# A change to a kernel

A Trainium2 kernel in raw Bass. Each change is traced through the code before it is run; then its result is given, and at the end why.

## The inputs

From the reference program:

~~~python
D_MODEL = 1024
BATCH = 1
SEQ = 128
DEPTH = 2
DEC_BATCH = 1
DEC_SEQ = 128
PAST_LEN = 128
GRID_W = 64
N_MIXERS = 2
N_ATTN_LAYERS = (DEPTH + N_MIXERS - 1) // N_MIXERS
N_CONV_LAYERS = DEPTH // N_MIXERS
N_HEADS = 8
HEAD_DIM = 64
V_DIM = 2 * HEAD_DIM
ROPE_THETA = 10000.0
Q_BLOCK = 128
CONV_WIDTH = 31
N_EXPERTS = 16
N_GROUPS = 4
EXPERTS_PER_GROUP = N_EXPERTS // N_GROUPS
TOP_K = 2
D_EXPERT = 512
EPS = 1e-6
kernel_name = 'hybrid_diffattn_conformer_moe_prefix_dit_step'
_drawn_inputs = setup_inputs
def setup_inputs(seed: int = 0) -> dict:
    key = jax.random.key(seed)
    ks = list(jax.random.split(key, 40))
    def nrm(i, shape, scale):
        return jax.random.normal(ks[i], shape, jnp.float32) * scale
    D = D_MODEL
    return {
        'x_prompt': nrm(0, (BATCH, SEQ, D), 1.0),
        'x_sample': nrm(1, (DEC_BATCH, DEC_SEQ, D), 1.0),
        'cache_k': nrm(2, (DEC_BATCH, N_ATTN_LAYERS, PAST_LEN, N_HEADS, 2 * HEAD_DIM), 1.0),
        'cache_v': nrm(3, (DEC_BATCH, N_ATTN_LAYERS, PAST_LEN, N_HEADS, V_DIM), 1.0),
        'c': nrm(4, (DEC_BATCH, D), 1.0),
        'c_ctx': nrm(5, (D,), 1.0),
        'norm1_g': 1.0 + nrm(6, (DEPTH, D), 0.02),
        'norm2_g': 1.0 + nrm(7, (DEPTH, D), 0.02),
        'ada_w': nrm(8, (DEPTH, D, 6 * D), 0.5 * D ** -0.5),
        'ada_b': nrm(9, (DEPTH, 6 * D), 0.01),
        'attn_w_qkv': nrm(10, (N_ATTN_LAYERS, D, 3 * D), D ** -0.5),
        'attn_w_o': nrm(11, (N_ATTN_LAYERS, D, D), D ** -0.5),
        'attn_lambda_q1': nrm(12, (N_ATTN_LAYERS, HEAD_DIM), 0.1),
        'attn_lambda_k1': nrm(13, (N_ATTN_LAYERS, HEAD_DIM), 0.1),
        'attn_lambda_q2': nrm(14, (N_ATTN_LAYERS, HEAD_DIM), 0.1),
        'attn_lambda_k2': nrm(15, (N_ATTN_LAYERS, HEAD_DIM), 0.1),
        'attn_subln_g': 1.0 + nrm(16, (N_ATTN_LAYERS, V_DIM), 0.02),
        'conv_w_pw1': nrm(17, (N_CONV_LAYERS, D, 2 * D), D ** -0.5),
        'conv_b_pw1': nrm(18, (N_CONV_LAYERS, 2 * D), 0.01),
        'conv_w_dw': nrm(19, (N_CONV_LAYERS, CONV_WIDTH, D), CONV_WIDTH ** -0.5),
        'conv_b_dw': nrm(20, (N_CONV_LAYERS, D), 0.01),
        'conv_ln_g': 1.0 + nrm(21, (N_CONV_LAYERS, D), 0.02),
        'conv_ln_b': nrm(22, (N_CONV_LAYERS, D), 0.01),
        'conv_w_pw2': nrm(23, (N_CONV_LAYERS, D, D), D ** -0.5),
        'conv_b_pw2': nrm(24, (N_CONV_LAYERS, D), 0.01),
        'router_w': nrm(25, (D, N_EXPERTS), D ** -0.5),
        'router_bias': nrm(26, (N_EXPERTS,), 0.01),
        'moe_w_gate': nrm(27, (DEPTH, N_EXPERTS, D, D_EXPERT), D ** -0.5),
        'moe_w_up': nrm(28, (DEPTH, N_EXPERTS, D, D_EXPERT), D ** -0.5),
        'moe_w_down': nrm(29, (DEPTH, N_EXPERTS, D_EXPERT, D), D_EXPERT ** -0.5),
        'final_norm_g': 1.0 + nrm(30, (D,), 0.02),
    }
def setup_inputs(seed=0):
    import zlib
    import numpy as np
    out = dict(_drawn_inputs(seed))
    spreads = {}
    factors = {'norm1_g': 2.8,
     'attn_lambda_q2': 8.396,
     'attn_subln_g': 3.379,
     'conv_b_pw1': 18.183,
     'conv_b_dw': 11.588,
     'conv_ln_g': 10.573,
     'conv_ln_b': 30.456,
     'conv_b_pw2': 8.0,
     'final_norm_g': 7.506,
     'cache_k': 8.0,
     'cache_v': 8.0}
    for name, (base, spread) in spreads.items():
        noise = np.random.default_rng([zlib.crc32(name.encode()), seed]).standard_normal(out[name].shape)
        drawn = base * np.exp(spread * noise) if base else spread * noise
        out[name] = jnp.asarray(drawn.astype(out[name].dtype))
    for name, factor in factors.items():
        out[name] = (out[name] * factor).astype(out[name].dtype)
    return out
~~~

## The kernel

This version passes the check below. Parts that the changes do not touch are left out, as marked.

~~~python
from contextlib import ExitStack
import numpy as np
import concourse.bass as bass
from concourse import mybir
F32 = mybir.dt.float32
F32R = mybir.dt.float32r
I32 = mybir.dt.int32
ALU = mybir.AluOpType
ACT = mybir.ActivationFunctionType
AX = mybir.AxisListType.X
P = 128
D = 1024
DC = D // P
T = 128
HT = T // 2
NH = 8
HD = 64
NE = 16
NG = 4
FE = 512
FC = FE // P
KW = 31
PAD = KW // 2
EPS = 1e-6
LAMBDA_INIT = 0.2
SLOTS = 64
CAP = 64
OVER = 3
FAR = 4096.0
BIG = 1e30
RING = 12
HI = 6
ADA_BLOCKS = 24
QKV_BLOCKS = 12
WO_BLOCKS = 4
PW1_BLOCKS = 8
PW2_BLOCKS = 4
MOE_BLOCKS = 96
MIX0_BLOCKS = ADA_BLOCKS + QKV_BLOCKS + WO_BLOCKS
MIX1_BLOCKS = ADA_BLOCKS + PW1_BLOCKS + PW2_BLOCKS
BASE_MIX = [0, MIX0_BLOCKS + MOE_BLOCKS]
BASE_MOE = [MIX0_BLOCKS, MIX0_BLOCKS + MOE_BLOCKS + MIX1_BLOCKS]
C_ID, C_ONE, C_TRI, C_SLOT, C_COS, C_SIN, C_PR4, C_PR16 = 0, 128, 256, 384, 512, 544, 576, 580
C_OVER = 596
C_FOLD = C_OVER + 64
C_ALL = C_FOLD + P
CONV_DVE = DC
OV_DVE, OV_PE = 18, 5
QK_ITEMS = [(2, 0, 0), (2, 0, 1), (1, 0, 0), (1, 0, 1), (0, 0, 0), (0, 0, 1),
            (0, 1, 0), (0, 1, 1), (1, 1, 0), (1, 1, 1)]
R_ADA = [0, 12]
R_G1 = [24, 26]
R_G2 = [28, 30]
R_FIN = 32
R_PW2 = 34
R_ALL = 36
V_BPW1, V_BDW, V_LNG, V_LNB, V_SUB, V_ALL = 0, 16, 24, 32, 40, 41
def constants():
    c = np.zeros((P, C_ALL), np.float32)
    c[:, C_ID:C_ID + P] = np.eye(P)
    c[:, C_ONE:C_ONE + P] = 1.0
    c[:, C_TRI:C_TRI + P] = np.triu(np.ones((P, P)), 1)
    slot = np.arange(P) % SLOTS
    c[:, C_SLOT:C_SLOT + P] = np.where(slot < CAP, slot, -1.0)
    c[:, C_OVER:C_OVER + SLOTS] = np.arange(SLOTS) + CAP
    for m in range(P):
        c[64 * (m // 64), C_FOLD + m] = c[64 * (m // 64) + 32, C_FOLD + m] = 1.0
    grid_w = 64
    rows = np.repeat(np.arange(T // grid_w, dtype=np.float32), grid_w)
    cols = np.tile(np.arange(grid_w, dtype=np.float32), T // grid_w)
    n_freq = HD // 4
    inv = (np.float32(10000.0) ** (-np.arange(n_freq, dtype=np.float32) / np.float32(n_freq))).astype(np.float32)
    ang = np.stack([rows[:, None] * inv, cols[:, None] * inv], axis=1).astype(np.float32)
    c[:, C_COS:C_COS + 32] = np.cos(ang).reshape(T, 32)
    c[:, C_SIN:C_SIN + 32] = np.sin(ang).reshape(T, 32)
    c[:, C_PR4:C_PR4 + NG] = np.arange(NG, 0, -1)
    c[:, C_PR16:C_PR16 + NE] = np.arange(NE, 0, -1)
    return c
def split_index(n):
    return n - sum(min(max(n - (BASE_MIX[k] + ADA_BLOCKS), 0), BASE_MOE[k] - BASE_MIX[k] - ADA_BLOCKS)
                   for k in range(2))
def expert_place(e, what):
    kind, half = "GDU".index(what[0]), int(what[1])
    if e == 0:
        return (0, None, 2)[kind] + half
    return 6 * e - 2 + (half if e == NE else 2 * kind + half)
def blocks_ahead(e):
    for step, what in ((e, "D1"), (e, "U0"), (e, "U1"), (e + 1, "G0"), (e + 1, "G1"), (e + 1, "D0")):
        exists = step <= NE and (step > 0 if what[0] == "D" else step < NE)
        yield expert_place(step, what) if exists else None
def trunk_kernel(nc, a, y_prompt, y_sample, new_k, new_v):
    ctx = ExitStack()
    with ctx:
        base = 16512
        place = [base]
        def at(name, off, shape, dt=F32):
            return nc.alloc_sbuf_tensor_at(name, shape, dt, offset=off)
        def take(n_bytes):
            off = place[0]
            place[0] += (n_bytes + 31) // 32 * 32
            return off
        def sb(name, shape, dt=F32):
            return at(name, take(4 * int(np.prod(shape[1:]))), shape, dt)
        ring = sb("ring", [P, RING, 4, 512])
        w_lo = [at(f"w_lo{k}", base + 8192 * k, [P, 4, 512], F32R) for k in range(RING)]
        split_at = take(HI * 8192)
        w_hi = at("w_hi", split_at, [P, HI, 4, 512], F32R)
        x = sb("x", [P, 2, D])
        h = sb("h", [P, 2, D])
        mod_at = take(6 * 4096)
        mod = at("mod", mod_at, [P, 6, D])
        hT_at = take(8192)
        hT = at("hT", hT_at, [P, DC, 2, T])
        hTm = at("hTm", hT_at, [P, DC, 2, P])
        moe_tmp = at("moe_tmp", hT_at, [P, 4, 512])
        condT = at("condT", hT_at, [P, DC, 4, 32], F32R)
        ada_part = at("ada_part", hT_at + 4096, [P, 2, 512])
        xs = at("xs", hT_at, [P, 2, DC, P], F32R)
        yh = at("yh", mod_at, [P, 2, 512], F32R)
        yl = at("yl", mod_at + 4096, [P, 2, 512], F32R)
        g_lo = at("g_lo", mod_at + 8192, [SLOTS, FE])
        g_sum = at("g_sum", mod_at + 10240, [SLOTS, FE])
        g_silu = at("g_silu", mod_at + 12288, [SLOTS, FE])
        u_lo = at("u_lo", mod_at + 14336, [SLOTS, FE])
        u_sum = at("u_sum", mod_at + 16384, [SLOTS, FE])
        act = at("act", mod_at + 18432, [P, FE])
        moe_at = take(2048 + 2048 + 2048)
        actT = at("actT", moe_at, [P, FC, P], F32R)
        selT = at("selT", moe_at + 2048, [P, 2, 2, P], F32R)
        p2 = at("p2", moe_at + 4096, [P, 2, 2, P])
        cache_v_sb = at("cache_v_sb", moe_at, [P, D])
        qkv = at("qkv", split_at, [P, 2, 3 * D])
        qT = at("qT", split_at + 24576, [P, NH, 2, T])
        kT = at("kT", split_at + 32768, [P, NH, 2, T])
        cache_k_sb = at("cache_k_sb", split_at + 40960, [P, D])
        ckT = at("ckT", split_at + 45056, [P, NH, T])
        probs = at("probs", split_at, [P, 2, 512])
        probsT = at("probsT", split_at + 12288, [P, 2, 2, P])
        rope_tmp = at("rope_tmp", split_at + 24576, [P, 2, 32, 2, 16])
        oT = at("oT", split_at + 24576, [P, NH, 2, P])
        o_sq = at("o_sq", split_at + 32768, [P, 2, D])
        u_pad = at("u_pad", split_at, [P, DC, 2, T + 2 * PAD])
        conv = at("conv", split_at + 10112, [P, DC, 2, T])
        conv_sq = at("conv_sq", split_at + 18304, [P, DC, 2, T])
        conv_act = at("conv_act", split_at + 26496, [P, DC, 2, 2, HT])
        mean = at("mean", split_at + 34688, [P, 2 * T])
        rstd_c = at("rstd_c", split_at + 35712, [P, 2 * T])
        sig = at("sig", split_at + 36736, [P, 2, 2 * T])
        wdw_rows = at("wdw_rows", split_at + 38784, [KW, D])
        over_w = at("over_w", split_at, [P, 6, 4, 512])
        over_p = at("over_p", moe_at, [P, 2, SLOTS])
        over_pT = at("over_pT", moe_at + 512, [SLOTS, 2, P])
# ... lines 153 to 179 left out
        bank = [ctx.enter_context(nc.psum_tensor(f"bank{i}", [P, 512], F32)) for i in range(8)]
        ACC, G, U, DN, X = bank[0:4], bank[4], bank[5], bank[6], bank[7]
        def sem(name):
            return ctx.enter_context(nc.semaphore(name))
        landed = [sem(f"landed{i}") for i in range(RING)]
        pe_used = sem("pe_used")
        hi_done, lo_done = sem("hi_done"), sem("lo_done")
        in_first, in_x, in_vec = sem("in_first"), sem("in_x"), sem("in_vec")
        in_cache_k, in_cache_v, in_wdw = sem("in_cache_k"), sem("in_cache_v"), sem("in_wdw")
# ... lines 189 to 204 left out
        sub_ms, sub_rms = sem("sub_ms"), sem("sub_rms")
        wdw_mm, wdw_ready, sig_done, u_done = sem("wdw_mm"), sem("wdw_ready"), sem("sig_done"), sem("u_done")
        pads_zero, conv_dve = sem("pads_zero"), sem("conv_dve")
        sum_mm, centred, squared, var_mm = sem("sum_mm"), sem("centred"), sem("squared"), sem("var_mm")
        var_ready, std_ready, scaled, conv_silu = (sem("var_ready"), sem("std_ready"), sem("scaled"),
                                                   sem("conv_silu"))
        logits_mm, scores_ready, assigned, pos_mm, routed = (
            sem("logits_mm"), sem("scores_ready"), sem("assigned"), sem("pos_mm"), sem("routed"))
        p2_built, gathered, xs_hi, xs_lo = sem("p2_built"), sem("gathered"), sem("xs_hi"), sem("xs_lo")
        g_low, g_folded = sem("g_low"), sem("g_folded")
        u_low, u_folded, silu_done = sem("u_low"), sem("u_folded"), sem("silu_done")
        sel_mm, sel_evac, act_done, actT_mm = sem("sel_mm"), sem("sel_evac"), sem("act_done"), sem("actT_mm")
        as_hi, as_lo = sem("as_hi"), sem("as_lo")
        yh_done, yl_done, scat = sem("yh_done"), sem("yl_done"), sem("scat")
        over = [{n: sem(f"over{k}_{n}") for n in ("w", "pe", "act", "dve")} for k in range(2)]
        fin_mm = sem("fin_mm")
        block = ctx.enter_context(nc.Block())
        def wait_block(eng, n, i=None):
            v = 16 * (n // RING + 1)
            eng.wait_ge(landed[n % RING], v if i is None else i * 16 + v)
        def high(sc, n, i=None):
            k = split_index(n)
            wait_block(sc, n, i)
            if k >= HI:
                sc.wait_ge(pe_used, lin(i, RING, block_before(k - HI) + 1))
            sc.activation(w_hi[:, k % HI, :, :], ring[:, n % RING, :, :], ACT.Copy).then_inc(hi_done, 1)
        def low(ve, n, i=None):
            k = split_index(n)
            ve.wait_ge(hi_done, lin(i, RING, k + 1))
            ve.tensor_tensor(w_lo[n % RING][:, :, :], ring[:, n % RING, :, :], w_hi[:, k % HI, :, :],
                             ALU.subtract).then_inc(lo_done, 1)
        def block_before(k):
            return next(n for n in range(BASE_MOE[1] + MOE_BLOCKS) if split_index(n + 1) == k + 1)
        def lin(i, per_i, const):
            return const if i is None else i * per_i + const
        def ada_block(layer, n):
            src = a["ada_w"][layer].rearrange("(p c) n -> p c n", c=DC)
            g, hf = n // 2, n % 2
            return src[:, 4 * hf:4 * hf + 4, g * 512:(g + 1) * 512]
        def qkv_block(n):
            src = a["attn_w_qkv"][0].rearrange("(p c) n -> p c n", c=DC)
            g, hf = n // 2, n % 2
            return src[:, 4 * hf:4 * hf + 4, g * 512:(g + 1) * 512]
        def wo_block(n):
            src = a["attn_w_o"][0].rearrange("(c p) n -> p c n", p=P)
            g, hf = n // 2, n % 2
            return src[:, 4 * hf:4 * hf + 4, g * 512:(g + 1) * 512]
        PW1_ORDER = [0, 2, 1, 3]
        def pw1_block(n):
            src = a["conv_w_pw1"][0].rearrange("(p c) n -> p c n", c=DC)
            g, hf = PW1_ORDER[n // 2], n % 2
            return src[:, 4 * hf:4 * hf + 4, g * 512:(g + 1) * 512]
        def pw2_block(n):
            src = a["conv_w_pw2"][0].rearrange("(c p) n -> p c n", p=P)
            g, hf = n // 2, n % 2
            return src[:, 4 * hf:4 * hf + 4, g * 512:(g + 1) * 512]
        def expert_block(layer, e, what):
            half = int(what[1])
            if what[0] == "D":
                src = a["moe_w_down"][layer, e].rearrange("(p c) n -> p c n", c=FC)
                return src[:, :, 512 * half:512 * half + 512]
            src = a["moe_w_gate" if what[0] == "G" else "moe_w_up"][layer, e].rearrange("(p c) f -> p c f", c=DC)
            return src[:, 4 * half:4 * half + 4, :]
        def mixed(dram, t, g):
            return dram[t * HT:(t + 1) * HT, :]
        xp, xl = a["x_prompt"][0], a["x_sample"][0]
        def evac_transposed(copy, ni, t, q):
            src = bank[2 * t + q][:, :]
            if ni % 2:
                return copy(hTm[:, 4 * q:4 * q + 4, t, :], src.rearrange("p (c i) -> p c i", c=4))
            return copy(hT[:, 4 * q:4 * q + 4, :, t * HT:(t + 1) * HT],
                        src.rearrange("p (c g i) -> p c g i", c=4, g=2))
        def qk_target(m):
            what, g, q = QK_ITEMS[m]
            return (ckT[:, 4 * q:4 * q + 4, :] if what == 2
                    else (qT, kT)[what][:, 4 * q:4 * q + 4, g, :])
        FIRST = [
            (cst[:, :], a["consts"]),
# ... lines 283 to 290 left out
        SMALL = [
# ... lines 292 to 303 left out
        IN_FIRST, IN_VEC = 16 * len(FIRST), 16 * len(SMALL)
        @block.sync
        def _(sp):
            def load(n, src, i=None):
                sp.dma_start(ring[:, n % RING, :, :], src).then_inc(landed[n % RING], 16)
            def free(n, i=None):
                if n >= 0:
                    sp.wait_ge(pe_used, lin(i, RING, n + 1))
            def moe_stream(layer):
                def expert_step(e0, i=None):
                    e = lin(i, 2, e0)
                    for what in ("G0", "G1", "D0", "D1", "U0", "U1"):
                        if (what[0] == "D" and e0 == 0) or (what[0] != "D" and e0 == NE):
                            continue
                        n = BASE_MOE[layer] + expert_place(e0, what)
                        free(n - RING, i)
                        load(n, expert_block(layer, e - 1 if what[0] == "D" else e, what))
                expert_step(0)
                expert_step(1)
# ... lines 323 to 327 left out
            def overflow(layer):
                sp.wait_ge(routed, 3 * layer + 3)
                n_over = sp.value_load(flag[0:1, 0:1], min_val=0, max_val=1)
                with sp.If(n_over > 0):
                    o = over[layer]
                    for r in range(OVER):
                        with sp.Fori(0, NE) as e:
                            sp.wait_ge(o["dve"], e * OV_DVE + (r * NE * OV_DVE + 1))
                            for j, what in enumerate(("G0", "G1", "U0", "U1", "D0", "D1")):
                                sp.dma_start(over_w[:, j, :, :], expert_block(layer, e, what)).then_inc(o["w"], 16)
            for dst, src in FIRST:
                sp.dma_start(dst, src).then_inc(in_first, 16)
# ... lines 340 to 371 left out
        def _(pe):
            def row_bcast(out, r, stop):
                return pe.matmul(out, ident[0:R_ALL, r:r + 1].broadcast_to([R_ALL, P]), rows[:, :],
                                 start=True, stop=stop)
            def adaln(layer):
# ... lines 377 to 379 left out
                def products(n):
                    if n >= 2:
                        pe.wait_ge(part_evac, 12 * layer + n - 1)
                    for hf in range(2):
                        b = BASE_MIX[layer] + 2 * n + hf
                        pe.wait_ge(lo_done, split_index(b) + 1)
                        for k in range(4):
                            for part, w in enumerate((w_hi[:, split_index(b) % HI], w_lo[b % RING][:, :, :])):
                                mm = pe.matmul(bank[n % 2][:, :], condT[:, 4 * hf + k, :, :], w[:, k, :],
                                               start=(hf == 0 and k == 0 and part == 0),
                                               stop=(hf == 1 and k == 3 and part == 1))
                        mm.then_inc(pe_used, 1)
                def fold(n):
                    pe.wait_ge(part_evac, 12 * layer + n + 1)
# ... lines 394 to 409 left out
            def transpose_h(ni):
                for t in range(2):
                    pe.wait_ge(h_ready, 2 * ni + t + 1)
                    for q in range(2):
                        for k in range(4):
                            c = 4 * q + k
                            mm = pe.transpose(bank[2 * t + q][:, k * P:(k + 1) * P],
                                              h[:, t, c::DC], ident)
                        mm.then_inc(hT_mm, 1)
                pe.wait_ge(hT_act, 2 * ni + 2)
                pe.wait_ge(hT_dve, 2 * ni + 2)
            def qkv_proj():
                for n in range(6):
# ... lines 423 to 425 left out
                    for hf in range(2):
                        b = ADA_BLOCKS + 2 * n + hf
                        wait_block(pe, b)
                        for k in range(4):
                            for g in range(2):
                                c = 4 * hf + k
                                mm = pe.matmul(bank[4 + 2 * (n % 2) + g][:, :], hT[:, c, g, :],
                                               ring[:, b % RING, k, :], start=(c == 0), stop=(c == DC - 1))
                        mm.then_inc(pe_used, 1)
            def qk_transposes():
                pe.wait_ge(qkv_c, 6)
                pe.wait_ge(in_cache_k, 16)
                for m, (what, g, q) in enumerate(QK_ITEMS):
                    if g == 1:
                        pe.wait_ge(roped, 1)
                    if m >= 4:
                        pe.wait_ge(qkT_act if m % 2 == 0 else qkT_dve, (m - 4) // 2 + 1)
                    for k in range(4):
                        hd = 4 * q + k
# ... lines 445 to 452 left out
            def scores(un):
                hd, g = un // 2, un % 2
                if un >= 2:
                    pe.wait_ge(exp_done, 2 * (un - 1))
                for m in range(2):
                    out = bank[4 + 2 * (un % 2) + m]
                    q = qT[HD * m:HD * m + HD, hd, g, :]
                    if g == 1:
                        pe.matmul(out[:, 0:P], q, ckT[HD * m:HD * m + HD, hd, :], start=True, stop=True)
                    mm = pe.matmul(out[:, g * P:(g + 1) * P], q, kT[HD * m:HD * m + HD, hd, g, :],
                                   start=True, stop=True)
                mm.then_inc(scores_mm, 1)
            def probs_transpose(un):
                g = un % 2
                pe.wait_ge(combined, un + 1)
                if un >= 2:
                    pe.wait_ge(pT_evac, un - 1)
                for kc in range(g + 1):
                    mm = pe.transpose(bank[un % 2][:, kc * P:(kc + 1) * P],
                                      probs[:, un % 2, kc * P:(kc + 1) * P], ident)
                mm.then_inc(pT_mm, 1)
            def pv(un):
                hd, g = un // 2, un % 2
                pe.wait_ge(pT_evac, un + 1)
                if un >= 2:
                    pe.wait_ge(o_evac, un - 1)
                for kc in range(g + 1):
                    val = (cache_v_sb[:, hd * P:(hd + 1) * P] if kc < g
                           else qkv[:, g, 2 * D + hd * P:2 * D + (hd + 1) * P])
                    mm = pe.matmul(bank[2 + un % 2][:, 0:P], probsT[:, un % 2, kc, :], val,
                                   start=(kc == 0), stop=(kc == g))
                mm.then_inc(pv_mm, 1)
            def attention():
# ... lines 486 to 504 left out
                for n in range(2):
                    for hf in range(2):
                        b = ADA_BLOCKS + QKV_BLOCKS + 2 * n + hf
                        wait_block(pe, b)
                        for k in range(4):
                            for t in range(2):
                                c = 4 * hf + k
                                mm = pe.matmul(bank[4 + 2 * n + t][:, :], oT[:, c, t, :],
                                               ring[:, b % RING, k, :], start=(c == 0), stop=(c == DC - 1))
                        mm.then_inc(pe_used, 1)
            def convolution():
                pe.wait_ge(in_wdw, 16)
# ... lines 517 to 519 left out
                mm.then_inc(wdw_mm, 1)
                b0 = BASE_MIX[1] + ADA_BLOCKS
                for n in range(4):
                    b = b0 + 2 * n
# ... lines 524 to 527 left out
                    for k in range(4):
                        for c in range(DC):
                            mm = pe.matmul(bank[2 * n + k // 2][:, (k % 2) * 256:(k % 2) * 256 + 256],
                                           ring[:, (b + c // 4) % RING, c % 4, k * P:(k + 1) * P],
                                           hT[:, c, :, :], start=(c == 0), stop=(c == DC - 1))
                            if k == 3 and c % 4 == 3:
                                mm.then_inc(pe_used, 1)
                pe.wait_ge(conv_dve, CONV_DVE * KW)
                for c in range(DC):
# ... lines 537 to 544 left out
                for n in range(2):
                    for t in range(2):
                        row_bcast(bank[4 + 2 * n + t][:, :], R_PW2 + n, False)
                    for hf in range(2):
                        b = b0 + PW1_BLOCKS + 2 * n + hf
                        wait_block(pe, b)
                        for k in range(4):
                            for t in range(2):
                                c = 4 * hf + k
                                mm = pe.matmul(bank[4 + 2 * n + t][:, :], conv_act[:, c, t, :, :],
                                               ring[:, b % RING, k, :], start=False, stop=(c == DC - 1))
                        mm.then_inc(pe_used, 1)
            def routing(layer):
                pe.wait_ge(x_mix, 4 * layer + 4)
                for t in range(2):
                    for c in range(DC):
                        mm = pe.matmul(G[:, t * NE:(t + 1) * NE], hTm[:, c, t, :], router[:, c, :],
                                       start=(c == 0), stop=(c == DC - 1))
                mm.then_inc(logits_mm, 1)
                pe.wait_ge(assigned, layer + 1)
                tri = cst[:, C_TRI:C_TRI + P]
                pe.matmul(U[:, 0:NE], tri, asg[:, 0, :], start=True, stop=True)
                pe.matmul(U[:, NE:2 * NE], ones, asg[:, 0, :], start=True, stop=False)
                pe.matmul(U[:, NE:2 * NE], tri, asg[:, 1, :], start=False, stop=True)
                pe.matmul(U[:, 2 * NE:3 * NE], ones, asg[:, 0, :], start=True, stop=False)
                pe.matmul(U[:, 2 * NE:3 * NE], ones, asg[:, 1, :], start=False, stop=True).then_inc(pos_mm, 1)
            def experts(layer):
                eo, b0 = NE * layer, BASE_MOE[layer]
                def gather(e0, i=None):
                    par = e0 % 2
                    pe.wait_ge(p2_built, lin(i, 6, 3 * (eo + e0 + 1)))
                    for c in range(DC):
                        for t in range(2):
                            mm = pe.matmul(X[:, c * SLOTS:(c + 1) * SLOTS], h[:, t, c::DC],
                                           p2[:, par, t, 0:SLOTS], start=(t == 0), stop=(t == 1))
                    mm.then_inc(gathered, 1)
                def split_product(out, lhs, k0, i, chunks, first, last):
                    n = b0 + k0
                    k = split_index(n)
                    pe.wait_ge(lo_done, lin(i, RING, k + 1))
                    for c in range(4):
                        for part, w in enumerate((w_hi[:, k % HI], w_lo[n % RING][:, :, :])):
                            mm = pe.matmul(out, lhs(chunks + c), w[:, c, :],
                                           start=(first and c == 0 and part == 0),
                                           stop=(last and c == 3 and part == 1))
                            if c == 3 and part == 1:
                                mm.then_inc(pe_used, 1)
                def scatter(e0, i=None):
                    pe.wait_ge(sel_evac, lin(i, 4, 2 * (eo + e0) + 2))
                    for hf in range(2):
                        pe.wait_ge(yl_done, lin(i, 4, 2 * (eo + e0) + hf + 1))
                        for t in range(2):
                            for y in (yh, yl):
                                mm = pe.matmul(ACC[2 * t + hf][:, :], selT[:, e0 % 2, t, :], y[:, hf, :],
                                               start=(e0 == 0 and y is yh), stop=(e0 == NE - 1 and y is yl))
                        mm.then_inc(scat, 1)
                def down(e0, hf, i=None):
                    if hf == 0:
                        pe.wait_ge(as_lo, lin(i, 2, eo + e0))
                    if 2 * (eo + e0 - 1) + hf:
                        pe.wait_ge(yl_done, lin(i, 4, 2 * (eo + e0 - 1) + hf))
                    split_product(DN[:, :], lambda c: actT[:, c, :], expert_place(e0, f"D{hf}"), i, 0, True, True)
                def expert_step(e0, i=None):
                    par = e0 % 2
                    if e0 < NE:
# ... lines 610 to 612 left out
                        for q in range(2):
                            split_product(G[:, :], lambda c: xs[:, par, c, :], expert_place(e0, f"G{q}"), i,
                                          4 * q, q == 0, q == 1)
                    if e0:
# ... lines 617 to 631 left out
                    if e0 < NE:
                        if eo + e0:
                            pe.wait_ge(u_folded, lin(i, 2, eo + e0))
                        for q in range(2):
                            split_product(U[:, :], lambda c: xs[:, par, c, :], expert_place(e0, f"U{q}"), i,
                                          4 * q, q == 0, q == 1)
                            if q == 0:
                                if e0 + 1 < NE:
                                    pe.wait_ge(xs_lo, lin(i, 2, eo + e0 + 2))
                                else:
                                    pe.wait_ge(as_lo, lin(i, 2, eo + e0))
                                for t in range(2):
# ... lines 644 to 663 left out
                            def dve_at(s):
                                pe.wait_ge(o["dve"], e * OV_DVE + (r * NE * OV_DVE + 1 + s))
# ... lines 666 to 724 left out
        def _(sc):
            def square_sums(ni):
                for t in range(2):
                    sc.activation(h[:, t, :], x[:, t, :], ACT.Square,
                                  accum_out=stat[:, t:t + 1]).then_inc(ssq, 1)
                sc.wait_ge(ms_ready, ni + 1)
                sc.activation(stat[:, 4:6], stat[:, 2:4], ACT.Sqrt).then_inc(rms_ready, 1)
            def evac_hT(ni):
                for q in range(2):
                    sc.wait_ge(hT_mm, 4 * ni + q + 1)
                    evac_transposed(lambda o, i_: sc.activation(o, i_, ACT.Copy), ni, 0, q).then_inc(hT_act, 1)
            def adaln(layer):
                if layer:
                    sc.wait_ge(x_moe, layer)
                def part(n):
                    sc.wait_ge(pe_used, BASE_MIX[layer] + 2 * n + 2)
                    if n >= 2:
                        sc.wait_ge(ada_mm, 12 * layer + n - 1)
                    sc.activation(ada_part[:, n % 2, :], bank[n % 2][:, :], ACT.Copy).then_inc(part_evac, 1)
                def weights(n):
                    i, j = n // 6, n % 6
                    if j in (2, 3):
                        q = j - 2
                        sc.wait_ge(ada_gmm, 4 * layer + 2 * i + q + 1)
                        sc.activation(mod[:, 3 * i + 1, q * 512:(q + 1) * 512], bank[6 + q][:, :],
                                      ACT.Copy).then_inc(ada_gcopy, 1)
# ... lines 751 to 758 left out
            def attention():
                for n in range(6):
                    sc.wait_ge(pe_used, ADA_BLOCKS + 2 * n + 2)
                    sc.activation(qkv[:, 0, n * 512:(n + 1) * 512], bank[4 + 2 * (n % 2)][:, :],
                                  ACT.Copy).then_inc(qkv_c, 1)
# ... lines 764 to 771 left out
                for un in range(2 * NH + 2):
                    if un < 2 * NH:
# ... lines 774 to 776 left out
                        if un >= 2:
                            sc.wait_ge(pT_mm, un - 1)
                        else:
                            sc.wait_ge(qk_mm, len(QK_ITEMS))
                        for m in range(2):
# ... lines 782 to 808 left out
            def convolution():
                for cc in range(DC):
                    q, k = cc // 4, cc % 4
                    sc.wait_ge(pe_used, BASE_MIX[1] + ADA_BLOCKS + 4 * q + 4)
                    if cc >= 2:
                        sc.wait_ge(u_done, cc - 1)
# ... lines 815 to 827 left out
            def experts(layer):
                eo, b0 = NE * layer, BASE_MOE[layer]
                def high_tokens(e0, i=None):
                    par = e0 % 2
                    sc.wait_ge(gathered, lin(i, 2, eo + e0 + 1))
                    if eo + e0 >= 2:
                        sc.wait_ge(pe_used, lin(i, RING, b0 + (expert_place(e0 - 2, "U1") + 1 if e0 >= 2 else 0)))
                    sc.activation(xs[:, par, :, 0:SLOTS], X[:, :].rearrange("p (c s) -> p c s", c=DC),
                                  ACT.Copy).then_inc(xs_hi, 1)
                def expert_step(e0, i=None):
                    ahead = blocks_ahead(e0)
                    def split():
                        n = next(ahead)
                        if n is not None:
                            high(sc, b0 + n, i)
                    if e0:
                        sc.wait_ge(pe_used, lin(i, RING, b0 + expert_place(e0 - 1, "U1") + 1))
                        if eo + e0 >= 2:
                            sc.wait_ge(u_folded, lin(i, 2, eo + e0 - 1))
                        sc.activation(u_lo[:, :], U[SLOTS:P, :], ACT.Copy).then_inc(u_low, 1)
                    split()
                    if e0 < NE:
                        sc.wait_ge(pe_used, lin(i, RING, b0 + expert_place(e0, "G1") + 1))
                        if eo + e0:
                            sc.wait_ge(g_folded, lin(i, 2, eo + e0))
                        sc.activation(g_lo[:, :], G[SLOTS:P, :], ACT.Copy).then_inc(g_low, 1)
                    if e0:
                        sc.wait_ge(actT_mm, lin(i, 2, eo + e0))
                        if eo + e0 >= 2:
                            sc.wait_ge(pe_used, lin(i, RING, b0 + (expert_place(e0 - 1, "D1") + 1 if e0 >= 2 else 0)))
                        sc.activation(actT[:, :, 0:SLOTS], X[:, :].rearrange("p (c s) -> p c s", c=FC)[:, :, 0:SLOTS],
                                      ACT.Copy).then_inc(as_hi, 1)
                    split()
                    if e0 < NE:
                        sc.wait_ge(g_folded, lin(i, 2, eo + e0 + 1))
                        if eo + e0:
                            sc.wait_ge(act_done, lin(i, 2, eo + e0))
                        sc.activation(g_silu[:, :], g_sum[:, :], ACT.Silu).then_inc(silu_done, 1)
                    split()
                    if e0:
                        high_result(e0, 0, i)
                    split()
                    if e0 + 1 < NE:
                        high_tokens(e0 + 1, i)
                    if e0:
                        high_result(e0, 1, i)
                    split()
                    if e0 < NE:
                        sc.wait_ge(sel_mm, lin(i, 2, eo + e0 + 1))
                        if eo + e0 >= 2:
                            sc.wait_ge(scat, lin(i, 4, 2 * (eo + e0 - 1)))
                        if eo + e0:
                            sc.wait_ge(act_done, lin(i, 2, eo + e0))
                        sc.activation(selT[:, e0 % 2, :, :], X[:, 0:2 * P], ACT.Copy).then_inc(sel_evac, 1)
                        sc.activation(gate_slot[:, :], X[:, 2 * P:2 * P + 1], ACT.Copy).then_inc(sel_evac, 1)
                    split()
                def high_result(e0, hf, i=None):
                    sc.wait_ge(pe_used, lin(i, RING, b0 + expert_place(e0, f"D{hf}") + 1))
                    if eo + e0 >= 2:
                        sc.wait_ge(scat, lin(i, 4, 2 * (eo + e0 - 2) + hf + 1))
                    sc.activation(yh[:, hf, :], DN[:, :], ACT.Copy).then_inc(yh_done, 1)
                sc.wait_ge(out_kv, 32)
                high(sc, b0)
                high(sc, b0 + 1)
                high_tokens(0)
                expert_step(0)
                expert_step(1)
                with sc.Fori(0, 6) as i:
                    expert_step(2, i)
                    expert_step(3, i)
                for e0 in range(14, NE + 1):
                    expert_step(e0)
            def overflow(layer):
                o = over[layer]
                n_over = sc.value_load(flag[0:1, 0:1], min_val=0, max_val=1)
                with sc.If(n_over > 0):
                    for r in range(OVER):
                        with sc.Fori(0, NE) as e:
                            sc.wait_ge(o["pe"], e * OV_PE + (r * NE * OV_PE + 2))
                            sc.activation(over_g[0:SLOTS, 0, :], G[0:SLOTS, :], ACT.Silu).then_inc(o["act"], 1)
# ... lines 908 to 917 left out
            for layer in range(2):
                adaln(layer)
                if layer:
                    sc.wait_ge(pe_used, BASE_MIX[1] + ADA_BLOCKS)
                    sc.dma_start(wdw_rows[:, :], a["conv_w_dw"][0]).then_inc(in_wdw, 16)
                else:
                    sc.wait_ge(pe_used, ADA_BLOCKS)
                    sc.dma_start(cache_k_sb[:, :], a["cache_k"][0, 0].rearrange("t h e -> t (h e)"))\
                      .then_inc(in_cache_k, 16)
# ... lines 927 to 929 left out
                if layer == 0:
                    attention()
                else:
                    convolution()
                sc.wait_ge(x_mix, 4 * layer + 4)
# ... lines 935 to 942 left out
            square_sums(4)
        def depthwise(eng, chunks, done):
            n = len(chunks)
            for k in range(KW):
                for ci, c in enumerate(chunks):
                    if k:
                        eng.wait_ge(done, (k - 1) * n + ci + 1)
                    shifted = u_pad[:, c, :, k:k + T]
                    if k == 0:
                        ins = eng.tensor_scalar(conv[:, c, :, :], shifted, wdw[:, c, 0:1],
                                                chan[:, V_BDW + c:V_BDW + c + 1], ALU.mult, ALU.add)
                    else:
                        ins = eng.scalar_tensor_tensor(out=conv[:, c, :, :], in0=shifted,
                                                       scalar=wdw[:, c, k:k + 1], in1=conv[:, c, :, :],
# ... lines 957 to 959 left out
        def _(pool):
            pool.wait_ge(pe_used, BASE_MIX[1] + ADA_BLOCKS)
            for lo in (0, PAD + T):
                pool.memset(u_pad[:, :, :, lo:lo + PAD], 0.0).then_inc(pads_zero, 1)
        @block.vector
        def _(ve):
            chain = [0]
            def link(ins):
                chain[0] += 1
                ins.then_inc(dve_chain, 1)
                ve.wait_ge(dve_chain, chain[0])
# ... lines 971 to 981 left out
                def finish(n):
                    i, j = n // 6, n % 6
                    ve.wait_ge(ada_mm, 12 * layer + n + 1)
                    dst = mod[:, 3 * i + j // 2, (j % 2) * 512:(j % 2) * 512 + 512]
                    src = bank[2 + n % 4][:, :]
                    if j in (2, 3):
                        ve.wait_ge(ada_gcopy, 4 * layer + 2 * i + j - 1)
                        ins = ve.scalar_tensor_tensor(out=dst, in0=src, scalar=1.0, in1=dst,
                                                      op0=ALU.add, op1=ALU.mult)
                    else:
                        ins = ve.tensor_copy(dst, src)
                    ins.then_inc(ada_evac, 1)
# ... lines 994 to 999 left out
            def rms(ni):
                ve.wait_ge(ssq, 2 * ni + 2)
                ve.tensor_scalar(stat[:, 2:4], stat[:, 0:2], 1.0 / D, EPS, ALU.mult, ALU.add).then_inc(ms_ready, 1)
                ve.wait_ge(rms_ready, ni + 1)
                link(ve.reciprocal(stat[:, 6:8], stat[:, 4:6]))
            def norm_mod(ni):
                layer, w = ni // 2, ni % 2
                rms(ni)
                ve.wait_ge(ada_evac, 12 * layer + 6 * w + 4)
                for t in range(2):
                    link(ve.scalar_tensor_tensor(out=h[:, t, :], in0=x[:, t, :], scalar=stat[:, 6 + t:7 + t],
                                                 in1=mod[:, 3 * w + 1, :], op0=ALU.mult, op1=ALU.mult))
                    ve.tensor_tensor(h[:, t, :], h[:, t, :], mod[:, 3 * w, :], ALU.add).then_inc(h_ready, 1)
                for q in range(2):
                    ve.wait_ge(hT_mm, 4 * ni + 2 + q + 1)
                    evac_transposed(ve.tensor_copy, ni, 1, q).then_inc(hT_dve, 1)
            def add_gated(layer, gate):
                for n in range(2):
                    ve.wait_ge(pe_used, BASE_MOE[layer] - 2 + 2 * n)
                    for t in range(2):
                        cols = slice(n * 512, (n + 1) * 512)
                        link(ve.tensor_tensor(h[:, t, cols], bank[4 + 2 * n + t][:, :], mod[:, gate, cols], ALU.mult))
                        ve.tensor_tensor(x[:, t, cols], x[:, t, cols], h[:, t, cols], ALU.add).then_inc(x_mix, 1)
                ve.wait_ge(x_mix, 4 * layer + 4)
            def attention():
                for n in range(6):
                    ve.wait_ge(pe_used, ADA_BLOCKS + 2 * n + 2)
                    ve.tensor_copy(qkv[:, 1, n * 512:(n + 1) * 512], bank[5 + 2 * (n % 2)][:, :]).then_inc(qkv_l, 1)
                ve.wait_ge(qkv_l, 6)
# ... lines 1029 to 1108 left out
            def first_max(out, v, n, prio, scratch, top):
                shape = [P, 2, n]
                link(ve.tensor_reduce(top, v, AX, ALU.max))
                link(ve.tensor_tensor(scratch, v, top.unsqueeze(2).broadcast_to(shape), ALU.is_equal))
                link(ve.tensor_tensor(scratch, scratch, prio.unsqueeze(1).broadcast_to(shape), ALU.mult))
                link(ve.tensor_reduce(top, scratch, AX, ALU.max))
                link(ve.tensor_tensor(out, scratch, top.unsqueeze(2).broadcast_to(shape), ALU.is_equal))
            def routing(layer):
                ve.wait_ge(scores_ready, layer + 1)
                def row(k, n=NE):
                    return rs[:, k, 0:2 * n].rearrange("p (t e) -> p t e", t=2)
                score, sel = row(0), row(1)
                prio4 = cst[:, C_PR4:C_PR4 + NG]
# ... lines 1122 to 1128 left out
                link(ve.tensor_tensor(pair[:, :, 5:6], s[:, :, 1:2], s[:, :, 2:3], ALU.add))
                link(ve.tensor_reduce(rs[:, 4, 0:8], pair, AX, ALU.max))
                best = row(6, NG)
                first_max(best, row(4, NG), NG, prio4, row(5, NG), rs[:, 7, 0:2])
# ... lines 1133 to 1154 left out
            def experts(layer):
                eo, b0 = NE * layer, BASE_MOE[layer]
                def build_p2(e0, i=None):
                    e = lin(i, 2, e0)
                    par = e0 % 2
                    if eo + e0 >= 2:
                        ve.wait_ge(sel_mm, lin(i, 2, eo + e0 - 1))
                    for t in range(2):
                        ve.tensor_scalar(p2[:, par, t, :], cst[:, C_SLOT:C_SLOT + P], pos[:, t, bass.ds(e, 1)],
                                         None, ALU.is_equal).then_inc(p2_built, 1)
                    ve.tensor_copy(gate_tok[:, par, :], gates[:, :, bass.ds(e, 1)].rearrange("p t o -> p (t o)"))\
                      .then_inc(p2_built, 1)
                def low_tokens(e0, i=None):
                    par = e0 % 2
                    ve.wait_ge(xs_hi, lin(i, 2, eo + e0 + 1))
                    ve.tensor_tensor(xs[:, par, :, SLOTS:P], X[:, :].rearrange("p (c s) -> p c s", c=DC),
                                     xs[:, par, :, 0:SLOTS], ALU.subtract).then_inc(xs_lo, 1)
                def low_result(e0, hf, i=None):
                    ve.wait_ge(yh_done, lin(i, 4, 2 * (eo + e0 - 1) + hf + 1))
                    ve.tensor_tensor(yl[:, hf, :], DN[:, :], yh[:, hf, :], ALU.subtract).then_inc(yl_done, 1)
                def expert_step(e0, i=None):
                    ahead = blocks_ahead(e0)
                    def split():
                        n = next(ahead)
                        if n is not None:
                            low(ve, b0 + n, i)
                    if e0:
                        ve.wait_ge(u_low, lin(i, 2, eo + e0))
                        if eo + e0 >= 2:
                            ve.wait_ge(act_done, lin(i, 2, eo + e0 - 1))
                        ve.tensor_tensor(u_sum[:, :], U[0:SLOTS, :], u_lo[:, :], ALU.add).then_inc(u_folded, 1)
                        ve.wait_ge(silu_done, lin(i, 2, eo + e0))
                        ve.wait_ge(u_folded, lin(i, 2, eo + e0))
                        ve.wait_ge(sel_evac, lin(i, 4, 2 * (eo + e0)))
                        if eo + e0 >= 2:
                            ve.wait_ge(actT_mm, lin(i, 2, eo + e0 - 1))
                        ve.scalar_tensor_tensor(out=act[0:SLOTS, :], in0=g_silu[:, :], scalar=gate_slot[0:SLOTS, :],
                                                in1=u_sum[:, :], op0=ALU.mult, op1=ALU.mult).then_inc(act_done, 1)
                    if e0 + 1 < NE:
                        build_p2(e0 + 1, i)
                    split()
                    if e0 < NE:
                        ve.wait_ge(g_low, lin(i, 2, eo + e0 + 1))
                        if eo + e0:
                            ve.wait_ge(silu_done, lin(i, 2, eo + e0))
                        ve.tensor_tensor(g_sum[:, :], G[0:SLOTS, :], g_lo[:, :], ALU.add).then_inc(g_folded, 1)
                    if e0:
                        ve.wait_ge(as_hi, lin(i, 2, eo + e0))
                        ve.tensor_tensor(actT[:, :, SLOTS:P],
                                         X[:, :].rearrange("p (c s) -> p c s", c=FC)[:, :, 0:SLOTS],
                                         actT[:, :, 0:SLOTS], ALU.subtract).then_inc(as_lo, 1)
                    split()
                    if e0:
                        low_result(e0, 0, i)
                    split()
                    split()
                    if e0 + 1 < NE:
                        low_tokens(e0 + 1, i)
                    if e0:
                        low_result(e0, 1, i)
                    split()
                    split()
                ve.memset(act[SLOTS:P, :], 0.0)
                build_p2(0)
                low(ve, b0)
                low(ve, b0 + 1)
                low_tokens(0)
                expert_step(0)
                expert_step(1)
                with ve.Fori(0, 6) as i:
                    expert_step(2, i)
                    expert_step(3, i)
                for e0 in range(14, NE + 1):
                    expert_step(e0)
                ve.wait_ge(scat, 2 * NE * (layer + 1))
                for t in range(2):
                    for hf in range(2):
                        cols = slice(hf * 512, (hf + 1) * 512)
                        link(ve.tensor_tensor(moe_tmp[:, 2 * t + hf, :], ACC[2 * t + hf][:, :], mod[:, 5, cols],
                                              ALU.mult))
                        ve.tensor_tensor(x[:, t, cols], x[:, t, cols], moe_tmp[:, 2 * t + hf, :],
                                         ALU.add).then_inc(x_add, 1)
                ve.wait_ge(x_add, 4 * layer + 4)
            def overflow(layer):
                o = over[layer]
# ... lines 1240 to 1245 left out
                            def sig_step(ins):
                                done[0] += 1
                                ins.then_inc(o["dve"], 1)
                                ve.wait_ge(o["dve"], e * OV_DVE + (r * NE * OV_DVE + 1 + done[0]))
                            def pe_at(s):
                                ve.wait_ge(o["pe"], e * OV_PE + (r * NE * OV_PE + s))
# ... lines 1252 to 1299 left out
            for layer in range(2):
                adaln(layer)
                norm_mod(2 * layer)
                if layer == 0:
                    attention()
                else:
                    convolution()
                add_gated(layer, 2)
# ... lines 1308 to 1320 left out
_INS = ['x_prompt', 'x_sample', 'cache_k', 'cache_v', 'c', 'c_ctx', 'norm1_g', 'norm2_g', 'ada_w', 'ada_b',
# ... lines 1322 to 1325 left out
def kernel(**inputs):
# ... lines 1327 to 1330 left out
    for name in _INS:
        arr = np.ascontiguousarray(inputs[name])
        arrays[f"in_{name}"] = arr
        a[name] = nc.dram_tensor(f"in_{name}", arr.shape, F32, kind="ExternalInput").ap()
    arrays["in_consts"] = constants()
    a["consts"] = nc.dram_tensor("in_consts", (P, C_ALL), F32, kind="ExternalInput").ap()
    shapes = [(1, T, D), (1, T, D), (1, 1, T, NH, 2 * HD), (1, 1, T, NH, 2 * HD)]
    outs = [nc.dram_tensor(f"out_{i}", s, F32, kind="ExternalOutput").ap() for i, s in enumerate(shapes)]
# ... lines 1339 to 1343 left out
~~~

## The check

Each version is built for the chip and then run in the instruction-level simulator with its race detector on. The run must end, and the outputs must be finite and agree with the reference within bounds. A version can fail by a data race, a semaphore race, a deadlock, NaN or inf, wrong values, a read of memory that it has not written, or a refusal by the build. The simulator fills memory that was never written with NaN and refuses most reads of bytes that still belong to an earlier tile.

## Change 1, to the kernel above

~~~diff
--- before.py
+++ after.py
@@ -29,7 +29,7 @@
 FAR = 4096.0
 BIG = 1e30
 RING = 12
-HI = 6
+HI = 5
 ADA_BLOCKS = 24
 QKV_BLOCKS = 12
 WO_BLOCKS = 4
@@ -76,17 +76,22 @@
     c[:, C_PR4:C_PR4 + NG] = np.arange(NG, 0, -1)
     c[:, C_PR16:C_PR16 + NE] = np.arange(NE, 0, -1)
     return c
-def split_index(n):
-    return n - sum(min(max(n - (BASE_MIX[k] + ADA_BLOCKS), 0), BASE_MOE[k] - BASE_MIX[k] - ADA_BLOCKS)
-                   for k in range(2))
 def expert_place(e, what):
     kind, half = "GDU".index(what[0]), int(what[1])
     if e == 0:
         return (0, None, 2)[kind] + half
     return 6 * e - 2 + (half if e == NE else 2 * kind + half)
+NATIVE = "U1"
+NOT_SPLIT = {BASE_MOE[k] + expert_place(e, NATIVE) for k in range(2) for e in range(NE)}
+for k in range(2):
+    NOT_SPLIT |= set(range(BASE_MIX[k] + ADA_BLOCKS, BASE_MOE[k]))
+SPLIT = [n for n in range(BASE_MOE[1] + MOE_BLOCKS) if n not in NOT_SPLIT]
+SPLITS = 10
+def split_index(n):
+    return sum(b < n for b in SPLIT)
 def blocks_ahead(e):
     for step, what in ((e, "D1"), (e, "U0"), (e, "U1"), (e + 1, "G0"), (e + 1, "G1"), (e + 1, "D0")):
-        exists = step <= NE and (step > 0 if what[0] == "D" else step < NE)
+        exists = what != NATIVE and step <= NE and (step > 0 if what[0] == "D" else step < NE)
         yield expert_place(step, what) if exists else None
 def trunk_kernel(nc, a, y_prompt, y_sample, new_k, new_v):
     ctx = ExitStack()
@@ -226,15 +231,13 @@
             k = split_index(n)
             wait_block(sc, n, i)
             if k >= HI:
-                sc.wait_ge(pe_used, lin(i, RING, block_before(k - HI) + 1))
+                sc.wait_ge(pe_used, lin(i, RING, SPLIT[k - HI] + 1))
             sc.activation(w_hi[:, k % HI, :, :], ring[:, n % RING, :, :], ACT.Copy).then_inc(hi_done, 1)
         def low(ve, n, i=None):
             k = split_index(n)
-            ve.wait_ge(hi_done, lin(i, RING, k + 1))
+            ve.wait_ge(hi_done, lin(i, SPLITS, k + 1))
             ve.tensor_tensor(w_lo[n % RING][:, :, :], ring[:, n % RING, :, :], w_hi[:, k % HI, :, :],
                              ALU.subtract).then_inc(lo_done, 1)
-        def block_before(k):
-            return next(n for n in range(BASE_MOE[1] + MOE_BLOCKS) if split_index(n + 1) == k + 1)
         def lin(i, per_i, const):
             return const if i is None else i * per_i + const
         def ada_block(layer, n):
@@ -580,8 +583,15 @@
                     mm.then_inc(gathered, 1)
                 def split_product(out, lhs, k0, i, chunks, first, last):
                     n = b0 + k0
+                    if n in NOT_SPLIT:
+                        wait_block(pe, n, i)
+                        for c in range(4):
+                            mm = pe.matmul(out, lhs(chunks + c).bitcast(F32), ring[:, n % RING, c, :],
+                                           start=(first and c == 0), stop=(last and c == 3))
+                        mm.then_inc(pe_used, 1)
+                        return
                     k = split_index(n)
-                    pe.wait_ge(lo_done, lin(i, RING, k + 1))
+                    pe.wait_ge(lo_done, lin(i, SPLITS, k + 1))
                     for c in range(4):
                         for part, w in enumerate((w_hi[:, k % HI], w_lo[n % RING][:, :, :])):
                             mm = pe.matmul(out, lhs(chunks + c), w[:, c, :],
@@ -869,9 +879,9 @@
                     split()
                     if e0 + 1 < NE:
                         high_tokens(e0 + 1, i)
+                    split()
                     if e0:
                         high_result(e0, 1, i)
-                    split()
                     if e0 < NE:
                         sc.wait_ge(sel_mm, lin(i, 2, eo + e0 + 1))
                         if eo + e0 >= 2:
@@ -1204,15 +1214,15 @@
                                          X[:, :].rearrange("p (c s) -> p c s", c=FC)[:, :, 0:SLOTS],
                                          actT[:, :, 0:SLOTS], ALU.subtract).then_inc(as_lo, 1)
                     split()
+                    split()
                     if e0:
                         low_result(e0, 0, i)
                     split()
-                    split()
                     if e0 + 1 < NE:
                         low_tokens(e0 + 1, i)
+                    split()
                     if e0:
                         low_result(e0, 1, i)
-                    split()
                     split()
                 ve.memset(act[SLOTS:P, :], 0.0)
                 build_p2(0)
~~~

### Trace

1. The hunks, in order.
- `HI = 6` becomes 5. This sets the size of `split_at = take(HI * 8192)`, the shape of `w_hi`, and every `k % HI` and `k >= HI`.
- `NATIVE`, `NOT_SPLIT`, `SPLIT`, `SPLITS = 10` and a new `split_index` arrive; `blocks_ahead` yields None for U1.
- `high` waits on `SPLIT[k - HI] + 1`; `low` scales `hi_done` by `SPLITS`; `block_before` goes.
- `split_product` gains a native branch: `wait_block`, four fp32 matmuls from `ring`, one `pe_used` increment. The split branch waits on `lo_done` scaled by `SPLITS`.
- ScalarE `expert_step`: the fifth `split()` moves ahead of `high_result(e0, 1)`.
- VectorE `expert_step`: its `split()` calls are regrouped around `low_result` and `low_tokens`.

2. Block numbering. Expert 0 has G0=0, G1=1, U0=2, U1=3. Step e≥1 has G0=6e-2, G1=6e-1, D0=6e, D1=6e+1, U0=6e+2, U1=6e+3. Step 16 has only D0=94 and D1=95. `NOT_SPLIT` therefore takes relative places 3, 9, ..., 93, which is 16 per layer, plus the mixer blocks. Two steps hold 12 blocks, 2 of them native, so 10 are split. `SPLITS = 10` matches.

3. Does the slot index hold inside `Fori(0, 6)`? A trip advances k by 10, and 10 % 5 = 0, so the static `k % HI` names the same `w_hi` slot on each trip. Step 2 of layer 0 starts at place 10; `SPLIT[k-5]` is the same kind one step earlier, place 4, and trip i adds 12 to both. The same holds at i=5. For layer 1 the index is again computed from the whole `SPLIT` list. The reuse wait covers exactly the last reader of the slot.

4. Can the smaller `w_hi` deadlock the expert pipeline? At step e the ScalarE order is D1(e), U0(e), none, G0(e+1), G1(e+1), D0(e+1). `high` of G1(e+1) waits for PE to finish G1(e); U0(e) waits for U0(e-1); D0(e+1) waits for D0(e). The step has already waited on G1(e) through `u_low`/`g_low`, and `high_result(e0, 0)` has waited for D0(e). VectorE calls `split()` in the kinds' order, and each `low` waits on a `hi_done` that ScalarE produces without needing a later VectorE action. `low` of G1(e+1) now comes before `low_result(e0, 1)`; ScalarE's `high` of it now comes before `high_result(e0, 1)` as well, so the swap is matched. No cycle appears in the printed lines.

5. The native branch. `wait_block(pe, n, i)` requires 16*(n//12+1)+16i on `landed[n % 12]`; step e0 trip i uses block n+12i, the same slot one round later, so the value is right. `lhs(...)` is `xs`, written as F32R and bitcast to F32, against `ring` in F32: same-width operands on both sides. `xs` holds high tokens in columns 0:64 and low tokens in 64:128, so U[0:64]+U[64:128] still gives the full product. Who ordered `xs` low before it? For q=0 the U0 matmuls in the same PE queue and the earlier gate products already needed it; the printed `xs_lo` wait at U concerns e0+1, and the wait for this step lies partly in left-out lines 610 to 612. `pe_used` rises once per block, so `free(n - RING)` still counts correctly. The ring slot is not touched by `low`, so PE reads the raw weights.

6. The mixer phases. Ada blocks are split statically: 24 per layer, with k from 0 to 23 and from 104. `high` at k≥5 waits for `SPLIT[k-5]`, which an in-order PE reaches. The loop of `adaln` on ScalarE is partly left out (751 to 758), so its exact interleaving stays unread.

7. Now the bytes behind `HI`. `take(HI * 8192)` reserved 49152 bytes; it now reserves 40960. The next reservation is `x = sb("x", [P, 2, D])`, with 8192 bytes, so `x` now begins at split_at+40960. Which tensors placed by hand on `split_at` go past 40960?
- `qkv` 0..24576, `qT` ..32768, `kT` ..40960: inside.
- `cache_k_sb` at +40960, 4096 bytes: exactly `x[:, 0, :]`.
- `ckT` at +45056, `[P, 8, 128]`, 4096 bytes: exactly `x[:, 1, :]`.
- `wdw_rows` at +38784, 4096 bytes, ends at 42880: the first 1920 bytes of `x[:, 0, :]`, on 31 partitions.
- `o_sq` at +32768, 8192 bytes, ends at 40960: inside.
- `over_w`, 49152 bytes: all of `x`, if the overflow branch runs.
The diff moves none of these offsets, and `x` is live through the whole trunk.

8. Does anything order the cache load against readers of `x`? ScalarE issues it in layer 0 after `sc.wait_ge(pe_used, ADA_BLOCKS)`, that is 24, as `sc.dma_start(cache_k_sb[:, :], ...)`. VectorE runs `adaln(0)` and then `norm_mod(0)`, which reads `in0=x[:, t, :]`. Its waits ahead of that read are `ssq`, `rms_ready`, `dve_chain` and `ada_evac`, none of them a product of the cache DMA. In the other direction, the printed ScalarE path has no wait on `h_ready` or `dve_chain` before the DMA. Even if `square_sums(0)` runs inside the left-out part, its wait on `ms_ready` precedes the `x` reads that form `h`. So the DMA write of `x[:, 0, :]` and the VectorE read are unordered, and both come just after the last ada product.

9. Could a left-out wait in `adaln` hide that race? Then the values would still be lost. `qk_target` writes `ckT` over `x[:, 1, :]`, and `add_gated` later executes `x[:, t, cols] + h[:, t, cols]` on cached keys instead of the residual. On a chip both outputs would likely be finite and wrong. `wdw_rows` repeats the pattern in layer 1: its DMA follows only `pe_used` ≥ BASE_MIX[1]+24, beside `norm_mod(2)` reading `x[:, 0, :]`.

10. Would the build object first? Allocation uses `alloc_sbuf_tensor_at` with explicit offsets, and `ring`/`w_lo` and `w_hi`/`qkv` already overlap on purpose, so an overlap is accepted. Total space shrinks by 8192 bytes.

11. Weighing. The native path, the counts and the reordered splits look sound. The shrunken `take` puts `x` under `cache_k_sb`, `ckT` and `wdw_rows`. The first meeting is the cache-key DMA against VectorE's read of `x` in `norm_mod(0)`, with no printed wait between them; corrupted residuals follow on any schedule. The race detector should report it before values are compared, so a data race is expected, with wrong values as the second possibility.

Verdict before the run: it fails with a data race (chance of passing: 2 in 100).

### Result

The version failed with a data race.

~~~text
RaceCondition: Single-core race (core 0)
WRITE(cache_k_sb_87) without proper synchronization with prior op WRITE(x_63) that updates in_x to 16, but this WRITE only waited on in_x >= 0. Both are SDMA packets (numbered per (queue, engine) ring, over the whole run, in the order their producers registered them): prior is packets on HWDGE queue of Activation (qActDynamicHW) engines 0,1,2,3,4,5,6,7,8,9,10,11,12,13,14,15 (#11 on engine 0); current is packets on HWDGE queue of Activation (qActDynamicHW) engines 0,1,2,3,4,5,6,7,8,9,10,11,12,13,14,15 (#16 on engine 0): the two DMAs spray these bytes over their engines differently (or the simul [cut]
Prior Instruction I-4275 : ACT DMACopy out=[dt.float32@x_63_set:[[2048, 64], [1, 1024]]] in=[dt.float32@in_x_prompt_set:[[1024, 64], [1, 1024]]] queue=qActDynamicHW mode=Copy oob_is_err=True cce_op=AluOpType.bypass single_packet=False ant_dge_precooked=False  update:S[in_x]+=16
Current Instruction I-4394 : ACT DMACopy wait:S[pe_used]>=24 out=[dt.float32@cache_k_sb_87_set:[[1024, 128], [1, 1024]]] in=[dt.float32@in_cache_k_set:[[1024, 128], [1, 1024]]] queue=qActDynamicHW mode=Copy oob_is_err=True cce_op=AluOpType.bypass single_packet=False ant_dge_precooked=True  update:S[in_cache_k]+=16
~~~

## Trying a fix

Steps 7 and 8 found it: I-4394 writes `cache_k_sb` after only `pe_used` >= 24, onto bytes that I-4275 loads into `x` under `in_x`. The message, cut partway, pairs two DMAs where step 8 paired DMA and read. The reservation must cover the 49152 bytes of `over_w` and `ckT`.

~~~diff
--- before.py
+++ after.py
@@ -109,5 +109,5 @@
         ring = sb("ring", [P, RING, 4, 512])
         w_lo = [at(f"w_lo{k}", base + 8192 * k, [P, 4, 512], F32R) for k in range(RING)]
-        split_at = take(HI * 8192)
+        split_at = take(6 * 8192)
         w_hi = at("w_hi", split_at, [P, HI, 4, 512], F32R)
         x = sb("x", [P, 2, D])
~~~

`x` again begins at `split_at` + 49152, beyond `cache_k_sb`, `ckT`, `wdw_rows` and `over_w`, while `w_hi` keeps five slots. The space total returns to that of the passing kernel. Slot reuse, the ten splits per two steps and the native U1 counts recount correctly. The remaining risk is a fault hidden until now, likeliest in the partly left-out `adaln` look-ahead with five slots, or in the mixed accumulation of U. Chance of passing: 88 in 100.

The patched version passed the check.

The run passes, so the overlap is cured with no added wait; it was not run on a chip. `w_hi` keeps five slots, and the change gives up the 8192 bytes per partition that the smaller reservation freed. The cause's "must cover" is too strong: moving the tensors that overhang would also do. The risks named for `adaln` and U did not appear.

## Why change 1 failed

The deciding rule is that two DMA writes to the same bytes need the first one known complete before the second is issued, for example by a wait on its semaphore, directly or through a chain of waits, even when both sit on one queue. It comes from the message, and the Trainium skill's DMA page agrees. A count of PE blocks says nothing about the load of `x`.

Before the change no such wait was needed: `HI = 6` reserved 49152 bytes, which ends exactly where `ckT` and `over_w` end, so `x` lay beyond.

A chip would be harmed too: by the code, `ckT` overwrites `x[:, 1, :]` before `add_gated` reads it, whatever order the two DMAs take. That run was not made.

The trace in hindsight. Step 7 decided it, and its offsets and the 1920-byte overhang recount correctly.

Step 11 is false in "The first meeting is the cache-key DMA against VectorE's read of `x`": the reported pair is the cache DMA against the DMA that loads `x`. Step 8 did not examine that load.

Step 4 is false in "already waited on G1(e) through `u_low`/`g_low`": ScalarE increments those; its wait is on `pe_used` at `expert_place(e0, "G1") + 1`. The conclusion there stands.

Steps 5, 6 and 8 lean on left-out lines. The first result settles the doubt in step 10, since the build accepted the overlap. The patched version keeps the native path, counts and reordered splits and passes, which supports steps 2 to 6.

To carry over. When a constant that sizes a reservation is reduced, recompute the end of every tensor placed by hand inside that reservation and compare it with the start of the next allocation. Include the DMA that first fills the neighbour among the accesses to order.
